# A change to a kernel

A Trainium2 kernel in raw Bass. Each change is traced through the code before it is run; then its result is given, and at the end why.

## The inputs

From the reference program:

~~~python
D_MODEL = 2048
BATCH = 1
SEQ = 512
DEPTH = 1
SGU_WIDTH = D_MODEL
SGU_GROUPS = 8
SGU_GROUP_DIM = SGU_WIDTH // SGU_GROUPS
SGU_CHUNK = 128
GLA_HEADS = 4
GLA_KEY_WIDTH = D_MODEL // 2
GLA_VALUE_WIDTH = D_MODEL
GLA_HEAD_K = GLA_KEY_WIDTH // GLA_HEADS
GLA_HEAD_V = GLA_VALUE_WIDTH // GLA_HEADS
GLA_GATE_RANK = 16
GLA_GATE_TEMP = 16.0
GLA_CHUNK = 64
PEER_HEADS = 8
PEER_N_KEYS = 128
PEER_N_EXPERTS = PEER_N_KEYS * PEER_N_KEYS
PEER_QUERY_DIM = 256
PEER_HALF = PEER_QUERY_DIM // 2
PEER_TOPK = 16
PEER_TOKEN_BLOCK = 64
EPS = 1e-6
IN_SPLIT_SIZES = (SGU_WIDTH, SGU_WIDTH,
                  GLA_KEY_WIDTH, GLA_KEY_WIDTH,
                  GLA_VALUE_WIDTH, GLA_VALUE_WIDTH,
                  GLA_GATE_RANK,
                  D_MODEL, D_MODEL)
IN_WIDTH = sum(IN_SPLIT_SIZES)
kernel_name = "hybrid_sgu_gla_peer_block"
_drawn_inputs = setup_inputs
def setup_inputs(seed: int = 0) -> dict:
    key = jax.random.key(seed)
    ks = jax.random.split(key, 20)
    f32 = jnp.float32
    L, D = DEPTH, D_MODEL
    def nrm(k, shape, scale):
        return jax.random.normal(k, shape, f32) * scale
    return {
        "x": jax.random.normal(ks[0], (BATCH, SEQ, D), f32),
        "g_mix": 1.0 + nrm(ks[1], (L, D), 0.02),
        "w_in": nrm(ks[2], (L, D, IN_WIDTH), D ** -0.5),
        "w_s": nrm(ks[3], (L, SGU_GROUPS, SGU_CHUNK, SGU_CHUNK), SGU_CHUNK ** -0.5),
        "b_s": 1.0 + nrm(ks[4], (L, SGU_GROUPS, SGU_CHUNK), 0.02),
        "ln_v_g": 1.0 + nrm(ks[5], (L, SGU_WIDTH), 0.02),
        "ln_v_b": nrm(ks[6], (L, SGU_WIDTH), 0.02),
        "w_alpha_up": nrm(ks[7], (L, GLA_GATE_RANK, GLA_KEY_WIDTH), GLA_GATE_RANK ** -0.5),
        "b_alpha": nrm(ks[8], (L, GLA_KEY_WIDTH), 0.02),
        "gla_norm_g": 1.0 + nrm(ks[9], (L, GLA_HEAD_V), 0.02),
        "w_branch_a": nrm(ks[10], (L, SGU_WIDTH, D), SGU_WIDTH ** -0.5),
        "w_branch_b": nrm(ks[11], (L, GLA_VALUE_WIDTH, D), GLA_VALUE_WIDTH ** -0.5),
        "w_out": nrm(ks[12], (L, D, D), D ** -0.5),
        "g_ffn": 1.0 + nrm(ks[13], (L, D), 0.02),
        "w_query": nrm(ks[14], (L, D, PEER_HEADS * PEER_QUERY_DIM), D ** -0.5),
        "sub_keys": nrm(ks[15], (L, PEER_HEADS, 2, PEER_N_KEYS, PEER_HALF), PEER_HALF ** -0.5),
        "expert_u": nrm(ks[16], (L, PEER_N_EXPERTS, D), D ** -0.5),
        "expert_v": nrm(ks[17], (L, PEER_N_EXPERTS, D), D ** -0.5),
        "g_final": 1.0 + nrm(ks[18], (D,), 0.02),
    }
def setup_inputs(seed=0):
    import zlib
    import numpy as np
    out = dict(_drawn_inputs(seed))
    spreads = {}
    factors = {'g_mix': 3.481,
     'b_s': 8.0,
     'ln_v_g': 8.0,
     'ln_v_b': 8.0,
     'b_alpha': 8.0,
     'gla_norm_g': 8.0,
     'g_ffn': 8.0,
     'w_query': 6.018,
     'sub_keys': 6.024,
     'expert_u': 6.629,
     'expert_v': 5.993,
     'g_final': 2.841}
    for name, (base, spread) in spreads.items():
        noise = np.random.default_rng([zlib.crc32(name.encode()), seed]).standard_normal(out[name].shape)
        drawn = base * np.exp(spread * noise) if base else spread * noise
        out[name] = __import__('jax').numpy.asarray(drawn.astype(out[name].dtype))
    for name, factor in factors.items():
        out[name] = (out[name] * factor).astype(out[name].dtype)
    return out
~~~

## The kernel

This version passes the check below. Parts that the changes do not touch are left out, as marked.

~~~python
from contextlib import ExitStack, contextmanager
import concourse.bass as bass
from concourse import mybir
F32 = mybir.dt.float32
F32R = mybir.dt.float32r
U32 = mybir.dt.uint32
BF16 = mybir.dt.bfloat16
ALU = mybir.AluOpType
ACT = mybir.ActivationFunctionType
AX_X = mybir.AxisListType.X
P = 128
T = 512
D = 2048
TT = T // P
KT = D // P
BW = 512
NB = D // BW
HEADS = 4
DK, DV = 256, 512
DT = DK // P
CHUNK = 64
NCH = T // CHUNK
GROUPS = 8
RANK = 16
# ... lines 25 to 29 left out
EPS = 1e-6
GATE_TEMP = 16.0
LOWEST = -3.4e38
WTOK = 8
STAGE_TOK = 64
# ... lines 35 to 41 stand in the diff
        self.base, self.k, self.total = start, 0, 0
    def next(self, by=1):
        self.k += by
        self.total += by
        return self.base + self.k
    def now(self, off=0):
        return self.base + (self.k + off)
def positions():
    unit, acc, evac, found = 0, 0, [1] * 4, {}
    for name, units, accs, reads in (
            ("alow", 1, 0, (1, 0, 0, 0)), ("v", KT, 3 * NB, (NB,) * 4), ("gates", 2 * KT, 0, (KT, KT, 0, 0)),
            ("spatial", KT, 0, (KT // 2, KT // 2, 0, 0)),
            ("attention", 12 * HEADS, 6 * HEADS, (3 * HEADS,) * 4),
# ... lines 55 to 59 left out
        found[name] = {"unit": unit, "acc": acc, "evac": list(evac)}
        unit, acc, evac = unit + units, acc + accs, [e + r for e, r in zip(evac, reads)]
    assert unit == N_UNITS
    return found
AT = positions()
@contextmanager
def repeat(eng, n, *counts):
    with eng.Fori(0, n) as i:
        starts = [(c.base, c.k, c.total) for c, _ in counts]
        for c, per in counts:
            c.base, c.k = i * per + (c.base + c.k), 0
        yield i
        for (c, per), (_, _, total) in zip(counts, starts):
            assert c.total - total == per, (c.total - total, per)
    for (c, per), (base, k, total) in zip(counts, starts):
        c.base, c.k, c.total = base + (k + n * per), 0, total + n * per
def program(nc, x, weights, g_mix, g_ffn, g_final, w_s_t, b_s, ln_g, ln_b, w_up, b_alpha, norm_g,
            keys_t, out):
    with ExitStack() as ctx:
        place = [nc.sbuf_base + 31 & ~31]
        def at(name, shape, dtype, offset):
            return nc.alloc_sbuf_tensor_at(name, shape, dtype, offset=offset)
        def room(kilobytes):
            start = place[0]
            place[0] += int(kilobytes * 1024)
            return start
        x_high = at("x_high", [P, KT, T], F32R, room(32))
        x_low = at("x_low", [P, KT, T], F32R, room(32))
# ... lines 88 to 115 left out
        balpha = c("balpha", [P, HEADS * DT])
# ... lines 117 to 125 left out
        head_inv = c("head_inv", [P, TT])
        var = c("var", [P, TT])
        var_root = c("var_root", [P, TT])
        var_inv = c("var_inv", [P, TT])
        bn = c("bn", [P, TT, NB, 6])
# ... lines 131 to 137 stand in the diff
        lng = c("lng", [P, D])
        lnb = c("lnb", [P, D])
        bs = c("bs", [P, GROUPS, P])
        ws = c("ws", [P, GROUPS, P])
        vstage = c("vstage", [P, TT, 2 * P])
        ws_stage = c("ws_stage", [P, P])
        sgu_act = c("sgu_act", [P, 2, T])
        sgu_sum = c("sgu_sum", [P, T])
        c = Region(kept, end)
# ... lines 147 to 157 stand in the diff
        merged = c("merged", [P, KT, T])
        gate_in = c("gate_in", [P, 2, T])
        gate_mul = c("gate_mul", [P, T])
        c = Region(region_c, end)
        skeys = c("skeys", [P, 2 * PH, KEYS])
        q_t = c("q_t", [P, 2, T])
        scores = c("scores", [P, 2, T])
# ... lines 165 to 175 left out
        act_out = at("act_out", [P, 2, T], F32, end - 4096)
# ... lines 177 to 184 left out
        idx1_t = c("idx1_t", [P, T])
        idx2_t = c("idx2_t", [P, T])
        gate_rest = c("gate_rest", [P, T])
        gate_rest2 = c("gate_rest2", [P, T])
        gate_parts = c("gate_parts", [P, 3, T], BF16)
# ... lines 190 to 194 left out
        act_in = at("act_in", [P, 2, EG, T], F32, region_b)
        gates_in = at("gates_in", [P, 2, EG, T], F32, region_b + 16 * 1024)
        a_high = at("a_high", [P, 2, EG, T], F32R, region_c)
        a_low = at("a_low", [P, 2, EG, T], F32R, region_c + 16 * 1024)
        gfin = at("gfin", [P, D], F32, region_c + 32 * 1024)
        assert region_c + 40 * 1024 <= end - 4096
        bank = [ctx.enter_context(nc.psum_tensor(f"bank{b}", [P, BW], F32)) for b in range(8)]
        gates_dram = nc.dram_tensor("gates_dram", (2 * KT, P, T), F32).ap()
        act_dram = nc.dram_tensor("act_dram", (ETILES, P, T), F32).ap()
        retrieved_dram = nc.dram_tensor("retrieved_dram", (ETILES, P, T), F32).ap()
        def sem(name):
            return ctx.enter_context(nc.semaphore(name))
# ... lines 207 to 211 left out
        evac = [sem(f"evac{b}") for b in range(4)]
# ... lines 213 to 231 left out
        sgu_done = sem("sgu_done")
        gates_out = [sem("gates_out0"), sem("gates_out1")]
        wup_staged = sem("wup_staged")
        z_done = sem("z_done")
        soft_done = sem("soft_done")
# ... lines 237 to 242 stand in the diff
        att_kept = sem("att_kept")
        state_mm = sem("state_mm")
        state_done = sem("state_done")
        o_mm = sem("o_mm")
        o_done = sem("o_done")
# ... lines 248 to 273 left out
        def _(sp):
            for t in range(TT):
                sp.dma_start(xa[:, t, :], x[t * P:(t + 1) * P, :]).then_inc(x_in[t], 16)
            unit = Count()
            for u in range(3):
                n = unit.next()
# ... lines 280 to 282 left out
            with repeat(sp, (N_UNITS - 3) // 2, (unit, 2)) as i:
                for slot in (1, 0):
                    n = unit.next()
                    sp.wait_ge(low_done, n - 2)
                    src = weights[bass.ds(i * 2 + (4 - slot), 1)].rearrange("a p n -> (a p) n")
                    sp.dma_start(raw[:, slot, :], src).then_inc(raw_in[slot], 16)
        @block.gpsimd
        def _(pool):
            step = Count()
            def then(ins):
                ins.then_inc(pool_step, 1)
                pool.wait_ge(pool_step, step.next())
            nc.gpsimd.iota(iota[:], pattern=[[1, KEYS]], base=0, channel_multiplier=0,
                           allow_small_or_imprecise_dtypes=True)
            nc.gpsimd.iota(iota16[:], pattern=[[1, TOPK]], base=0, channel_multiplier=0,
                           allow_small_or_imprecise_dtypes=True)
            then(nc.gpsimd.memset(ident[:], 0.0))
            nc.gpsimd.affine_select(out=ident[:], in_=ident[:], compare_op=ALU.not_equal, fill=1.0, base=0,
                                    pattern=[[-1, P]], channel_multiplier=1).then_inc(const_made, 1)
            then(nc.gpsimd.memset(scan_keep[:], 1.0))
            nc.gpsimd.memset(scan_keep[:].rearrange("p (n c) -> p n c", c=CHUNK)[:, :, 0:1], 0.0)
# ... lines 304 to 312 stand in the diff
                                    channel_multiplier=-1).then_inc(const_made, 1)
            unit = Count()
            def low_part(slot):
                pool.wait_ge(high_done, unit.next())
# ... lines 317 to 319 left out
            with repeat(pool, (N_UNITS - 1) // 2, (unit, 2)):
# ... lines 321 to 323 left out
        def _(act):
            step = Count()
            unit, slot = Count(), 0
            slot_in = [Count(), Count()]
            turns = Count()
            def then(ins):
                ins.then_inc(act_step, 1)
                act.wait_ge(act_step, step.next())
            def high_part(first=False):
                nonlocal slot
                n = unit.next()
                if not first:
# ... lines 336 to 339 left out
            def units(n):
                return [(unit, n), (slot_in[0], 8 * n), (slot_in[1], 8 * n)]
# ... lines 342 to 346 left out
            def square_sum(t, part, start, stop):
                nc.scalar.activation(xb[:, t, start:stop], xa[:, t, start:stop], ACT.Square,
                                     accum_out=squares[:, part, t:t + 1]).then_inc(sq_done, 1)
            for b in range(4):
# ... lines 351 to 357 stand in the diff
            for t in range(TT):
                act.wait_ge(x_in[t], 16)
                square_sum(t, 0, 0, D - BW)
                square_sum(t, 1, D - BW, D)
            act.wait_ge(ms_done, 1)
            nc.scalar.activation(norm_root[:], norm_ms[:], ACT.Sqrt).then_inc(root_done, 1)
            high_part(first=True)
            high_part(first=True)
            act.wait_ge(const_in, 16 * N_CONST)
            high_turned(lambda k: gmix[:, k:k + 1])
            act.wait_ge(unit_done, 1)
            nc.scalar.activation(alow_t[0:RANK, :], bank[0][0:RANK, :], ACT.Copy).then_inc(evac[0], 1)
            high_part()
            start = AT["v"]
            acc, done = Count(start["acc"]), Count(start["unit"])
            with repeat(act, NB, *units(4), (acc, 3), (done, 4)) as nb:
                for kg in range(4):
                    now = done.next()
                    if kg == 3:
                        for t in range(TT):
                            if t < TT - 1:
                                act.wait_ge(acc_done, acc.next())
                            else:
                                act.wait_ge(unit_done, now)
                            nc.scalar.activation(xa[:, t, bass.ds(nb * BW, BW)], bank[t][:],
# ... lines 383 to 387 left out
            done = Count(start["unit"])
            read = [Count(start["evac"][j]) for j in range(2)]
            stored = [Count(), Count()]
            def gate_unit(j, index, first):
                high_part()
                act.wait_ge(unit_done, done.next())
                if not first:
                    act.wait_ge(gates_out[j], stored[j].now())
                nc.scalar.activation(sgu_act[:, j, :], bank[j][:], ACT.Sigmoid).then_inc(evac[j], 1)
                act.wait_ge(evac[j], read[j].next())
                stored[j].next(16)
                dst = gates_dram[index] if isinstance(index, int) else gates_dram[
                    bass.ds(index, 1)].rearrange("a p n -> (a p) n")
# ... lines 401 to 403 left out
            with repeat(act, KT - 1, *units(2), (done, 2), (read[0], 1), (read[1], 1), (stored[0], 16),
# ... lines 405 to 407 left out
            for j in range(2):
                act.wait_ge(gates_out[j], stored[j].now())
            done, used = Count(AT["spatial"]["unit"]), Count()
            def u_unit(j, first):
                high_part()
                act.wait_ge(unit_done, done.next())
                if not first:
                    act.wait_ge(sgu_done, used.next())
                nc.scalar.activation(sgu_act[:, j, :], bank[j][:], ACT.Gelu).then_inc(evac[j], 1)
            for j in range(2):
                u_unit(j, True)
# ... lines 419 to 430 stand in the diff
                for dt in range(DT):
                    bias = balpha[:, bass.ds(h * DT + dt, 1)]
                    tmp = k_inv[:, dt, :]
                    then(nc.scalar.activation(tmp, bank[6 + dt][:], ACT.Abs, bias=bias))
                for dt in range(DT):
                    tmp = k_inv[:, dt, :]
                    ins = nc.scalar.activation(tmp, tmp, ACT.Exp, scale=-1.0)
                then(ins)
                for dt in range(DT):
                    tmp = k_inv[:, dt, :]
# ... lines 441 to 444 left out
                act.wait_ge(cum_done, head)
                nc.scalar.activation(q_dec[:], k_end[:], ACT.Exp, scale=1.0 / GATE_TEMP)
                nc.scalar.activation(k_inv[:], k_end[:], ACT.Exp,
# ... lines 448 to 450 left out
                now = done.next()
                for t in range(TT):
                    if t < TT - 1:
                        act.wait_ge(acc_done, acc.next())
                    else:
                        act.wait_ge(unit_done, now)
                    nc.scalar.activation(vals[:, t, :], bank[t][:], ACT.Copy).then_inc(evac[t], 1)
# ... lines 458 to 463 left out
                act.wait_ge(ke_turned, head)
                for dt in range(DT):
                    ins = nc.scalar.activation(
                        k_end_t[:, :, dt * P:(dt + 1) * P],
# ... lines 468 to 471 left out
                def o_tile(t):
                    o = bank[5 - t % 2]
                    act.wait_ge(o_mm, tiles.next())
                    nc.scalar.activation(silu_out[:, 0, :], o[:], ACT.Square,
                                         accum_out=head_squares[:, t:t + 1])
                    nc.scalar.activation(xb[:, t, bass.ds(h * DV, DV)], o[:], ACT.Copy).then_inc(o_done, 1)
                    act.wait_ge(o_done, tiles.now())
# ... lines 479 to 487 stand in the diff
                now = done.next()
                def silu(t):
                    if t < TT - 1:
                        act.wait_ge(acc_done, acc.next())
                    else:
                        act.wait_ge(unit_done, now)
                    if t >= 2:
                        act.wait_ge(y_done, silu_used.now(t + 1))
                    nc.scalar.activation(silu_out[:, t % 2, :], bank[t][:], ACT.Silu).then_inc(evac[t], 1)
                o_tile(3)
                act.wait_ge(head_ms_done, head)
# ... lines 499 to 503 left out
            act.wait_ge(sgu_done, KT)
# ... lines 505 to 507 left out
            def load_gate(index, slot, wait):
                if wait:
                    act.wait_ge(evac[slot], read[slot].next())
                src = gates_dram[index] if isinstance(index, int) else gates_dram[
                    bass.ds(index, 1)].rearrange("a p n -> (a p) n")
                act.dma_start(gate_in[:, slot, :], src).then_inc(gate_loaded[slot], 16)
            act.wait_ge(y_done, HEADS * TT)
# ... lines 515 to 518 left out
            read = [Count(AT["merge_spatial"]["evac"][j]) for j in range(2)]
            with repeat(act, KT // 2, *units(2), (read[0], 1), (read[1], 1)) as i:
# ... lines 521 to 524 left out
            with repeat(act, KT // 2 - 1, *units(2), (read[0], 1), (read[1], 1)) as i:
# ... lines 526 to 535 left out
            with repeat(act, 2 * (NB - 1), *units(2)):
# ... lines 537 to 549 left out
            done, scans, used = Count(AT["query"]["unit"]), Count(), Count()
            def query_head(first):
# ... lines 552 to 555 left out
                for p in range(2):
                    act.wait_ge(scored, scans.next())
                    if not first:
# ... lines 559 to 561 left out
            with repeat(act, PH - 1, *units(2), (done, 2), (scans, 2), (used, 2)):
                query_head(False)
            start = AT["experts"]
            done = Count(start["unit"])
            read = [Count(start["evac"][j]) for j in range(2)]
            stored = [Count(), Count()]
            steps = Count(1)
            def expert_unit(j, index, first=False):
                high_part()
                act.wait_ge(unit_done, done.next())
                if not first:
                    act.wait_ge(act_stored[j], stored[j].now())
                nc.scalar.activation(act_out[:, j, :], bank[j][:], ACT.Gelu).then_inc(evac[j], 1)
                act.wait_ge(evac[j], read[j].next())
                stored[j].next(16)
                dst = act_dram[index] if isinstance(index, int) else act_dram[
                    bass.ds(index, 1)].rearrange("a p n -> (a p) n")
                act.dma_start(dst, act_out[:, j, :]).then_inc(act_stored[j], 16)
            def experts(n):
                return [*units(n), (done, n), (read[0], n // 2), (read[1], n // 2), (stored[0], 8 * n),
                        (stored[1], 8 * n)]
            def gate_step(j, token):
                act.wait_ge(step_mm, steps.next())
                for half in range(2):
                    where = stage[:, :, bass.ds(token + 4 * half, 4)] if not isinstance(
                        token, int) else stage[:, :, token + 4 * half:token + 4 * half + 4]
                    ins = nc.scalar.activation(
                        where.rearrange("p i t -> p t i"),
                        bank[4 + 2 * j + half][:].rearrange("p (t i) -> p t i", i=P), ACT.Copy)
                ins.then_inc(step_out, 1)
            def pairs(n, index, then_do=None):
                with repeat(act, n, *experts(2)) as i:
# ... lines 594 to 606 left out
            def stage_units(s, first=False, last=False):
                index = s * STAGE_UNITS + LEAD
                if not first:
                    act.wait_ge(stage_out, kept_stages.now())
# ... lines 611 to 615 left out
                act.wait_ge(step_out, steps.now(1))
                index = index + STAGE_TOK // WTOK
                for n in range(STAGE_UNITS - STAGE_TOK // WTOK):
# ... lines 619 to 624 left out
                    elif last:
                        if n == PIECES:
                            act.wait_ge(stage_out, kept_stages.now())
# ... lines 628 to 631 left out
            def load_pair(group, slot):
                for dram, tile in ((act_dram, act_in), (retrieved_dram, gates_in)):
                    src = dram[group * EG:(group + 1) * EG] if isinstance(group, int) else dram[
                        bass.ds(group * EG, EG)]
# ... lines 636 to 642 left out
            n_stages = T // STAGE_TOK
            stage_units(0, first=True)
            with repeat(act, n_stages - 2, *experts(STAGE_UNITS), (steps, STAGE_TOK // WTOK),
# ... lines 646 to 660 left out
            for j in range(2):
                act.wait_ge(act_stored[j], stored[j].now())
# ... lines 663 to 666 left out
            with repeat(act, n_groups // 2 - 2, *units(8), (products, 2), (lows, 2)) as i:
# ... lines 668 to 691 left out
        def _(dve):
            step = Count()
            turns, xh = Count(), Count()
            def then(ins):
                ins.then_inc(dve_step, 1)
                dve.wait_ge(dve_step, step.next())
            def norm_rows(k):
                dve.wait_ge(sq_done, 2 * TT * (k + 1))
                then(nc.vector.tensor_tensor(squares_sum[:], squares[:, 0, :], squares[:, 1, :], ALU.add))
                nc.vector.tensor_scalar(norm_ms[:], squares_sum[:], 1.0 / D, EPS, ALU.mult,
# ... lines 702 to 704 left out
                for t in range(TT):
                    nc.vector.tensor_scalar(xb[:, t, :], xa[:, t, :], norm_inv[:, t:t + 1], None,
                                            ALU.mult).then_inc(normed, 1)
            def low_turned(gain):
                for k in range(KT):
                    dve.wait_ge(xh_done, xh.next())
                    nc.vector.scalar_tensor_tensor(
                        out=x_low[:, k, :], in0=bank[4 + k % 4][:], scalar=gain(k),
                        in1=x_high[:, k, :].bitcast(F32), op0=ALU.mult, op1=ALU.subtract).then_inc(xl_done, 1)
            norm_rows(0)
            low_turned(lambda k: gmix[:, k:k + 1])
            read = [Count(AT["v"]["evac"][t]) for t in range(TT)]
            with repeat(dve, NB, (step, 1), *[(read[t], 1) for t in range(TT)]) as nb:
                for t in range(TT):
                    dve.wait_ge(evac[t], read[t].next())
                    ins = nc.vector.bn_stats(bn[:, t, bass.ds(nb, 1), :].rearrange("p a s -> p (a s)"),
                                             xa[:, t, bass.ds(nb * BW, BW)])
# ... lines 722 to 728 left out
            for t in range(TT):
                ins = nc.vector.tensor_scalar(xa[:, t, :], xa[:, t, :], mean_var[:, t, 0:1], var_inv[:, t:t + 1],
                                              ALU.subtract, ALU.mult)
            then(ins)
            read = [Count(AT["spatial"]["evac"][j]) for j in range(2)]
            mixes, products = Count(), Count()
            dve.wait_ge(const_made, 2)
            def over_tokens(ap, n):
                return ap.unsqueeze(1).to_broadcast([P, TT, n])
            with repeat(dve, GROUPS, (mixes, 2), (products, 2), (read[0], 1), (read[1], 1), (step, 3)) as g:
                nc.vector.tensor_copy(ws_stage[:], ws[:, bass.ds(g, 1), :].rearrange("p a t -> p (a t)"))
                then(nc.vector.tensor_tensor(vstage[:], xa[:, :, bass.ds(g * (2 * P), 2 * P)],
                                             over_tokens(lng[:, bass.ds(g * (2 * P), 2 * P)], 2 * P), ALU.mult))
                nc.vector.tensor_tensor(vstage[:], vstage[:],
                                        over_tokens(lnb[:, bass.ds(g * (2 * P), 2 * P)], 2 * P),
                                        ALU.add).then_inc(vstage_done, 1)
                for j in range(2):
                    dve.wait_ge(mixed, mixes.next())
                    then(nc.vector.tensor_tensor(
                        sgu_sum[:].rearrange("p (t c) -> p t c", c=P),
                        bank[4 + j][:].rearrange("p (t c) -> p t c", c=P),
                        bs[:, bass.ds(g, 1), :].to_broadcast([P, TT, P]), ALU.add))
                    dve.wait_ge(evac[j], read[j].next())
                    nc.vector.tensor_tensor(
                        xa[:, :, bass.ds(g * (2 * P) + j * P, P)],
                        sgu_sum[:].rearrange("p (t c) -> p t c", c=P),
                        sgu_act[:, j, :].rearrange("p (t c) -> p t c", c=P), ALU.mult).then_inc(sgu_done, 1)
                    dve.wait_ge(sgu_done, products.next())
            nc.vector.memset(att_t[:], 0.0)
            start = AT["attention"]
# ... lines 759 to 769 stand in the diff
                                                  0.0, ALU.add, ALU.min)
                then(ins)
                then(nc.vector.tensor_tensor(q_dec[:], q_dec[:], k_inv[:], ALU.subtract))
                for dt in range(DT):
                    ins = nc.vector.tensor_tensor_scan(k_end[:, dt, :], scan_keep[:], q_dec[:, dt, :], 0.0,
# ... lines 775 to 781 stand in the diff
                for dt in range(DT):
                    dve.wait_ge(unit_done, done.next())
                    read[dt].next()
                    nc.vector.tensor_tensor(k_inv[:, dt, :], bank[dt][:], k_inv[:, dt, :],
                                            ALU.mult).then_inc(evac[dt], 1)
                    dve.wait_ge(evac[dt], read[dt].now())
# ... lines 788 to 794 stand in the diff
                    read[2 + dt].next()
# ... lines 796 to 813 stand in the diff
                dve.wait_ge(o_done, tiles.now(TT))
                nc.vector.tensor_scalar(head_ms[:], head_squares[:], 1.0 / DV, EPS, ALU.mult,
                                        ALU.add).then_inc(head_ms_done, 1)
                dve.wait_ge(head_rooted, head)
                then(nc.vector.reciprocal(head_inv[:], head_root[:]))
                for t in range(TT):
                    tiles.next()
                    dve.wait_ge(evac[t], read[t].next())
                    nc.vector.scalar_tensor_tensor(
                        out=xb[:, t, bass.ds(h * DV, DV)], in0=xb[:, t, bass.ds(h * DV, DV)],
                        scalar=head_inv[:, t:t + 1], in1=silu_out[:, t % 2, :], op0=ALU.mult,
                        op1=ALU.mult).then_inc(y_done, 1)
# ... lines 826 to 831 left out
            done = Count(AT["merge_spatial"]["unit"])
            loads = [Count(), Count()]
            with repeat(dve, KT // 2, (done, 2), (loads[0], 16), (loads[1], 16)) as i:
                for j in range(2):
                    dve.wait_ge(unit_done, done.next())
                    dve.wait_ge(gate_loaded[j], loads[j].next(16))
                    nc.vector.tensor_tensor(merged[:, bass.ds(i * 2 + j, 1), :].rearrange("p a t -> p (a t)"),
                                            bank[j][:], gate_in[:, j, :], ALU.mult).then_inc(evac[j], 1)
            low_turned(lambda k: normg[:, k % (DV // P):k % (DV // P) + 1])
            read = [Count(AT["merge_attention"]["evac"][j]) for j in range(2)]
            merges = Count()
            with repeat(dve, KT // 2, (merges, 2), (done, 2), (loads[0], 16), (loads[1], 16), (read[0], 1),
                        (read[1], 1)) as i:
                for j in range(2):
                    dve.wait_ge(unit_done, done.next())
                    dve.wait_ge(gate_loaded[j], loads[j].next(16))
                    nc.vector.tensor_tensor(gate_mul[:], bank[j][:], gate_in[:, j, :],
                                            ALU.mult).then_inc(evac[j], 1)
                    dve.wait_ge(evac[j], read[j].next())
                    tile = merged[:, bass.ds(i * 2 + j, 1), :].rearrange("p a t -> p (a t)")
# ... lines 852 to 858 left out
            done, acc = Count(start["unit"]), Count(start["acc"])
            dve.wait_ge(x_again, 16)
            with repeat(dve, NB, (done, 4), (acc, 3)) as nb:
                for t in range(TT):
# ... lines 863 to 866 left out
                    where = xa[:, t, bass.ds(nb * BW, BW)]
# ... lines 868 to 891 left out
            with repeat(dve, PH, (scans, 2), (step, 13)) as h:
                for p in range(2):
# ... lines 894 to 896 left out
                    nc.vector.tensor_copy(
                        all_i[:, :, p, bass.ds(h, 1), :].rearrange("p t a k -> p t (a k)"),
                        top_i[:, :, p, :]).then_inc(topped, 1)
                for t in range(TT):
                    ins = nc.vector.tensor_tensor(
                        cand[:, t, :].rearrange("p (a b) -> p a b", b=TOPK),
                        top_v[:, t, 0, :].unsqueeze(2).to_broadcast([P, TOPK, TOPK]),
                        top_v[:, t, 1, :].unsqueeze(1).to_broadcast([P, TOPK, TOPK]), ALU.add)
# ... lines 905 to 907 left out
                nc.vector.tensor_copy(all_best[:, :, bass.ds(h, 1), :].rearrange("p t a k -> p t (a k)"), best[:])
                nc.vector.tensor_copy(all_pos[:, :, bass.ds(h, 1), :].rearrange("p t a k -> p t (a k)"), pos[:])
# ... lines 910 to 913 left out
            nc.vector.tensor_tensor(best_v, best_v,
                                    peer_sum[:, 0, :].unsqueeze(2).to_broadcast([P, TT * PH, TOPK]),
# ... lines 916 to 920 left out
            for t in range(TT):
                for p in range(2):
                    then(nc.vector.tensor_tensor(onehot16[:], iota16[:].unsqueeze(1).to_broadcast([P, P, TOPK]),
                                                 pos_f[:, p, t, :].unsqueeze(2).to_broadcast([P, P, TOPK]),
                                                 ALU.is_equal))
                    then(nc.vector.tensor_tensor(
                        picked[:].rearrange("p (h k) a -> p h k a", k=TOPK),
                        onehot16[:].rearrange("p (h k) a -> p h k a", k=TOPK),
                        all_i[:, t, p, :, :].unsqueeze(2).to_broadcast([P, PH, TOPK, TOPK]), ALU.mult))
# ... lines 930 to 933 left out
            nc.vector.tensor_tensor(best_v, best_v,
                                    peer_sum[:, 1, :].unsqueeze(2).to_broadcast([P, TT * PH, TOPK]),
                                    ALU.mult).then_inc(slots_done, 1)
# ... lines 937 to 956 left out
            def product(slot):
                dve.wait_ge(pair_in[slot], pairs[slot].next(32))
                nc.vector.tensor_tensor(act_in[:, slot, :, :], act_in[:, slot, :, :], gates_in[:, slot, :, :],
                                        ALU.mult).then_inc(product_done, 1)
# ... lines 961 to 965 left out
            done, acc = Count(start["unit"]), Count(start["acc"])
# ... lines 967 to 981 left out
            with repeat(dve, ETILES // EG // 2 - 1, (done, 2 * NB), (acc, 6 * NB), (pairs[0], 32),
# ... lines 983 to 988 left out
            for t in range(TT):
# ... lines 990 to 992 left out
                nc.vector.tensor_scalar(norm_ms[:, t:t + 1], squares_sum[:, t:t + 1], 1.0 / D, EPS, ALU.mult,
# ... lines 994 to 996 left out
                nc.vector.scalar_tensor_tensor(out=xb[:, t, :], in0=xa[:, t, :], scalar=norm_inv[:, t:t + 1],
                                               in1=gfin[:], op0=ALU.mult, op1=ALU.mult).then_inc(normed, 1)
        @block.tensor
        def _(pe):
            unit, slot = Count(), 0
            free = [Count() for _ in range(4)]
            filled = Count()
            def weights_ready():
                pe.wait_ge(low_done, unit.next())
            def column(b, tile_waits=None):
                nonlocal slot
                weights_ready()
                pe.wait_ge(evac[b], free[b].next())
                for k in range(KT):
                    if tile_waits is not None:
                        pe.wait_ge(xl_done, tile_waits * KT + k + 1)
                    w = slice(k * P, (k + 1) * P)
# ... lines 1014 to 1019 left out
            def block_unit(kg, refill=None, pause=lambda n: None):
# ... lines 1021 to 1023 left out
                for t in range(TT):
                    if kg == 0:
                        pe.wait_ge(evac[t], free[t].next())
                    for kk in range(4):
# ... lines 1028 to 1030 left out
                        x_t, w = slice(t * P, (t + 1) * P), slice(kk * BW, (kk + 1) * BW)
                        for left, right, first, last in ((x_high, high, k == 0, False), (x_high, low, False, False),
                                                         (x_low, high, False, k == KT - 1)):
                            ins = nc.tensor.matmul(bank[t][:], left[:, k, x_t], right[:, slot, w], start=first,
# ... lines 1035 to 1043 left out
            def banks(n):
                return [(free[b], n) for b in range(4)]
            refills = Count()
            def turn(src):
                base = refills.now()
                for k in range(KT):
                    if k >= 4:
                        pe.wait_ge(xl_done, base + k - 3)
# ... lines 1052 to 1060 left out
            with repeat(pe, NB, (unit, 4), *banks(1)):
                for kg in range(4):
                    block_unit(kg)
            with repeat(pe, KT, (unit, 2), (free[0], 1), (free[1], 1)):
# ... lines 1065 to 1067 left out
            def u_group(first):
                group = groups.next()
                for j in range(2):
# ... lines 1071 to 1073 left out
                    if not first:
                        pe.wait_ge(sgu_done, mixes.next())
                    for t in range(TT):
                        ins = nc.tensor.matmul(bank[4 + j][:, t * P:(t + 1) * P], vstage[:, t, j * P:(j + 1) * P],
                                               ws_stage[:], start=True, stop=True)
                    ins.then_inc(mixed, 1)
# ... lines 1080 to 1090 stand in the diff
                ins.then_inc(z_done, 1)
                for kg in range(1, 4):
                    block_unit(kg)
                column(0)
                column(1)
                column(2)
                pe.wait_ge(k_done, head)
                for dt in range(DT):
                    for t in range(TT):
                        ins = nc.tensor.transpose(bank[4 + dt][:, t * P:(t + 1) * P],
# ... lines 1101 to 1153 stand in the diff
            column(0, tile_waits=1)
            column(1)
            with repeat(pe, KT // 2 - 1, *column_pair):
                column(0)
                column(1)
            refills = Count(2 * KT)
            pe.wait_ge(y_done, HEADS * TT)
# ... lines 1161 to 1163 left out
            with repeat(pe, KT // 2 - 1, *column_pair):
# ... lines 1165 to 1168 left out
            with repeat(pe, NB - 1, (unit, 4), *banks(1)):
# ... lines 1170 to 1176 left out
            def query_head(h, first):
                column(0, tile_waits=4 if first else None)
                column(1)
                for p in range(2):
                    pe.wait_ge(evac[p], free[p].now(1))
                    if not first:
                        pe.wait_ge(scores_done, scans.next())
                    for t in range(TT):
                        k = skeys[:, p, :] if first else skeys[:, bass.ds(h * 2 + p, 1), :].rearrange(
# ... lines 1186 to 1190 left out
            with repeat(pe, PH - 1, *column_pair, (scans, 2)) as h:
                query_head(h + 1, False)
            with repeat(pe, LEAD // 2, *column_pair):
# ... lines 1194 to 1213 left out
            with repeat(pe, T // STAGE_TOK, (unit, STAGE_UNITS), (free[0], STAGE_UNITS // 2),
                        (free[1], STAGE_UNITS // 2), (made, spt), (outs, spt)):
                with repeat(pe, spt // 2, *column_pair, (made, 2), (outs, 2)):
# ... lines 1217 to 1219 left out
                with repeat(pe, (STAGE_UNITS - spt) // 2, *column_pair):
# ... lines 1221 to 1223 left out
            with repeat(pe, ETILES // EG // 2, (unit, 2 * NB), *banks(2 * NB), (lows, 2)):
                for g in range(2):
                    pe.wait_ge(al_done, lows.next())
                    for db in range(NB):
                        weights_ready()
                        for t in range(TT):
                            pe.wait_ge(evac[t], free[t].next())
                            for e in range(EG):
                                a_t, w = slice(t * P, (t + 1) * P), slice(e * BW, (e + 1) * BW)
# ... lines 1233 to 1240 left out
_CONSTS = ("g_mix", "g_ffn", "g_final", "w_s_t", "b_s", "ln_g", "ln_b", "w_up", "b_alpha", "norm_g", "keys_t")
def kernel(**inputs):
# ... lines 1243 to 1253 left out
    for name, n in (("u", D), ("v", D), ("q", HEADS * DK), ("k", HEADS * DK), ("vals", HEADS * DV),
                    ("r", HEADS * DV), ("alow", RANK), ("gate_a", D), ("gate_b", D)):
# ... lines 1256 to 1261 left out
    for h in range(HEADS):
        stream += [blocks(part("vals", h * DV, DV)), columns(part("k", h * DK, DK)),
                   columns(part("q", h * DK, DK)), blocks(part("r", h * DV, DV))]
# ... lines 1265 to 1269 left out
    arrays = {
        "x": a["x"][0],
        "weights": np.concatenate(stream),
        "g_mix": a["g_mix"][0].reshape(KT, P).T,
        "g_ffn": a["g_ffn"][0].reshape(KT, P).T,
        "g_final": a["g_final"],
        "w_s_t": a["w_s"][0].transpose(2, 0, 1),
# ... lines 1277 to 1286 left out
    ins = {name: nc.dram_tensor(name, value.shape, mybir.dt.from_np(value.dtype), kind="ExternalInput").ap()
           for name, value in arrays.items()}
# ... lines 1289 to 1292 left out
~~~

## The check

Each version is built for the chip and then run in the instruction-level simulator with its race detector on. The run must end, and the outputs must be finite and agree with the reference within bounds. A version can fail by a data race, a semaphore race, a deadlock, NaN or inf, wrong values, a read of memory that it has not written, or a refusal by the build. The simulator fills memory that was never written with NaN and refuses most reads of bytes that still belong to an earlier tile. The race detector takes semaphore waits and drains, with what follows from them, as order. Queue order serves between TensorE's matmuls and transposes, except in the row-tile case below; on another engine it does not order a compute instruction's write after an earlier compute instruction's read, whatever the distance. It also counts as data races, when nothing orders them, two engines on one PSUM bank and 32-partition quadrant, reads included; two matmuls from different row tiles of one tiling mode into one bank and quadrant; and two Pool instructions in which different Q7 cores both read or both write the same 16 partitions, the cores being counted from each operand's start partition. A wait on an engine's compute instruction covers its earlier compute instructions. Most reads of SBUF or PSUM bytes last written under another tensor's name are refused, padding included.

## Change 1, to the kernel above

~~~diff
--- before.py
+++ after.py
@@ -35,7 +35,7 @@
 LEAD = 16
 STAGE_UNITS = (ETILES - LEAD) // (T // STAGE_TOK)
 PIECES = 4
-N_CONST = 9
+N_CONST = 8
 N_UNITS = 1 + KT + 2 * KT + KT + HEADS * (2 * 2 + 4 + 4) + 4 * KT + ETILES + ETILES
 class Count:
     def __init__(self, start=0):
@@ -131,7 +131,6 @@
         mean_var = c("mean_var", [P, TT, 2])
         c = Region(region_c, end)
         alow_t = c("alow_t", [P, T])
-        wup = c("wup", [P, HEADS * DK])
         scan_keep = c("scan_keep", [P, T])
         att_keep = c("att_keep", [P, P])
         kept = c.at
@@ -147,11 +146,14 @@
         k_inv = c("k_inv", [P, DT, T])
         k_end = c("k_end", [P, DT, T])
         q_dec = c("q_dec", [P, DT, T])
+        q_in = c("q_in", [P, DT, T])
         vals = c("vals", [P, TT, DV])
         k_end_t = c("k_end_t", [P, TT, DK])
         att_t = c("att_t", [P, TT, P])
         state = c("state", [P, DT, DV])
         decay = c("decay", [P, DT, NCH])
+        k_decay = c("k_decay", [P, DT, NCH])
+        q_decay = c("q_decay", [P, DT, NCH])
         wup_stage = c("wup_stage", [P, DK])
         silu_out = c("silu_out", [P, 2, DV])
         c = Region(region_c, end)
@@ -237,6 +239,7 @@
         cum_done = sem("cum_done")
         exps_done = sem("exps_done")
         k_done = sem("k_done")
+        q_done = sem("q_done")
         ke_turned = sem("ke_turned")
         ke_done = sem("ke_done")
         att_done = sem("att_done")
@@ -304,9 +307,6 @@
             then(nc.gpsimd.memset(att_keep[:], 1.0))
             then(nc.gpsimd.affine_select(out=att_keep[:], in_=att_keep[:], compare_op=ALU.is_ge, fill=0.0,
                                          base=0, pattern=[[1, P]], channel_multiplier=-1))
-            second = att_keep[:, CHUNK:P]
-            then(nc.gpsimd.affine_select(out=second, in_=second, compare_op=ALU.is_ge, fill=0.0, base=-CHUNK,
-                                         pattern=[[0, CHUNK]], channel_multiplier=1))
             pool.wait_ge(const_in, 16 * N_CONST)
             nc.gpsimd.affine_select(out=ws[:], in_=ws[:], compare_op=ALU.is_ge, fill=0.0, base=0,
                                     pattern=[[0, GROUPS], [1, P]],
@@ -351,7 +351,7 @@
                 act.sem_inc(evac[b], 1)
             act.sem_inc(step_out, 2)
             for dst, src in ((gmix[:], g_mix), (gffn[:], g_ffn), (normg[:], norm_g), (balpha[:], b_alpha),
-                             (wup[0:RANK, :], w_up), (ws[:], w_s_t),
+                             (ws[:], w_s_t),
                              (lng[:], ln_g.partition_broadcast(P)), (lnb[:], ln_b.partition_broadcast(P)),
                              (bs[:].rearrange("p g t -> p (g t)"), b_s.partition_broadcast(P))):
                 act.dma_start(dst, src).then_inc(const_in, 16)
@@ -419,12 +419,14 @@
             with repeat(act, KT // 2 - 1, *units(2), (done, 2), (used, 2)):
                 for j in range(2):
                     u_unit(j, False)
+            act.wait_ge(sgu_done, KT)
             start = AT["attention"]
             done, acc = Count(start["unit"]), Count(start["acc"])
             heads, silu_used, tiles = Count(), Count(-2), Count()
             with repeat(act, HEADS, *units(12), (done, 12), (acc, 6), (heads, 1), (silu_used, TT),
                         (tiles, TT), (step, 3)) as h:
                 head = heads.next()
+                act.dma_start(wup_stage[0:RANK, :], w_up[:, bass.ds(h * DK, DK)]).then_inc(wup_staged, 16)
                 high_part()
                 done.next()
                 act.wait_ge(z_done, head)
@@ -479,9 +481,9 @@
                 done.next()
                 high_part()
                 o_tile(0)
+                o_tile(1)
                 done.next()
                 high_part()
-                o_tile(1)
                 o_tile(2)
                 done.next()
                 high_part()
@@ -759,11 +761,9 @@
             done, heads, states = Count(start["unit"]), Count(), Count()
             read = [Count(start["evac"][t]) for t in range(TT)]
             tiles = Count()
-            with repeat(dve, HEADS, (done, 12), (heads, 1), (states, NCH - 1), (tiles, TT),
-                        *[(read[t], 3) for t in range(TT)], (step, 3)) as h:
+            with repeat(dve, HEADS, (done, 12), (heads, 1), (states, TT - 1), (tiles, TT),
+                        *[(read[t], 3) for t in range(TT)], (step, 6)) as h:
                 head = heads.next()
-                nc.vector.tensor_copy(wup_stage[0:RANK, :],
-                                      wup[0:RANK, bass.ds(h * DK, DK)]).then_inc(wup_staged, 1)
                 dve.wait_ge(soft_done, head)
                 for dt in range(DT):
                     ins = nc.vector.tensor_scalar(q_dec[:, dt, :], bank[6 + dt][:], balpha[:, bass.ds(h * DT + dt, 1)],
@@ -775,7 +775,13 @@
                                                        ALU.mult, ALU.add)
                 ins.then_inc(cum_done, 1)
                 dve.wait_ge(exps_done, head)
-                nc.vector.tensor_copy(decay[:], q_dec[:].rearrange("p d (n c) -> p d n c", c=CHUNK)[:, :, :, CHUNK - 1])
+                then(nc.vector.tensor_copy(decay[:], q_dec[:].rearrange(
+                    "p d (n c) -> p d n c", c=CHUNK)[:, :, :, CHUNK - 1]))
+                in_pairs = [tile[:].rearrange("p d (t b) -> p (d t) b", b=2) for tile in (decay, k_decay, q_decay)]
+                nc.vector.memset(q_decay[:], 1.0)
+                then(nc.vector.tensor_copy(k_decay[:], decay[:]))
+                nc.vector.tensor_tensor(in_pairs[1][:, :, 0], in_pairs[0][:, :, 0], in_pairs[0][:, :, 1], ALU.mult)
+                then(nc.vector.tensor_copy(in_pairs[2][:, :, 1], in_pairs[0][:, :, 0]))
                 done.next(4)
                 for t in range(TT):
                     read[t].next()
@@ -788,7 +794,7 @@
                     ins = nc.vector.tensor_tensor(
                         k_end[:, dt, :].rearrange("p (n c) -> p n c", c=CHUNK),
                         k_inv[:, dt, :].rearrange("p (n c) -> p n c", c=CHUNK),
-                        decay[:, dt, :].unsqueeze(2).to_broadcast([P, NCH, CHUNK]), ALU.mult)
+                        k_decay[:, dt, :].unsqueeze(2).to_broadcast([P, NCH, CHUNK]), ALU.mult)
                 ins.then_inc(k_done, 1)
                 for dt in range(DT):
                     dve.wait_ge(unit_done, done.next())
@@ -796,18 +802,24 @@
                     nc.vector.scalar_tensor_tensor(out=q_dec[:, dt, :], in0=bank[2 + dt][:], scalar=float(DK) ** -0.5,
                                                    in1=q_dec[:, dt, :], op0=ALU.mult,
                                                    op1=ALU.mult).then_inc(evac[2 + dt], 1)
+                    dve.wait_ge(evac[2 + dt], read[2 + dt].now())
+                    ins = nc.vector.tensor_tensor(
+                        q_in[:, dt, :].rearrange("p (n c) -> p n c", c=CHUNK),
+                        q_dec[:, dt, :].rearrange("p (n c) -> p n c", c=CHUNK),
+                        q_decay[:, dt, :].unsqueeze(2).to_broadcast([P, NCH, CHUNK]), ALU.mult)
+                ins.then_inc(q_done, 1)
                 dve.wait_ge(att_done, head)
                 nc.vector.memset(wait_at[:], 0.0)
                 nc.vector.copy_predicated(att_t[:], att_keep[:].bitcast(U32).unsqueeze(1).to_broadcast([P, TT, P]),
                                           bank[4][:].rearrange("p (t c) -> p t c", c=P)).then_inc(att_kept, 1)
-                for n in range(NCH - 1):
+                for n in range(TT - 1):
                     dve.wait_ge(state_mm, states.next())
                     for dt in range(DT):
                         if n == 0:
                             ins = nc.vector.tensor_copy(state[:, dt, :], bank[6 + dt][:])
                         else:
                             ins = nc.vector.scalar_tensor_tensor(
-                                out=state[:, dt, :], in0=state[:, dt, :], scalar=decay[:, dt, n:n + 1],
+                                out=state[:, dt, :], in0=state[:, dt, :], scalar=k_decay[:, dt, 2 * n:2 * n + 1],
                                 in1=bank[6 + dt][:], op0=ALU.mult, op1=ALU.add)
                     ins.then_inc(state_done, 1)
                 done.next(4)
@@ -1080,11 +1092,12 @@
             u_group(True)
             with repeat(pe, GROUPS - 1, (unit, 2), (free[0], 1), (free[1], 1), (groups, 1), (mixes, 2)):
                 u_group(False)
-            heads, states, o_tiles = Count(), Count(), Count()
-            with repeat(pe, HEADS, (unit, 12), *banks(3), (heads, 1), (states, NCH - 1), (o_tiles, TT)):
+            heads, states, o_tiles, stages = Count(), Count(), Count(), Count()
+            with repeat(pe, HEADS, (unit, 12), *banks(3), (heads, 1), (states, TT - 1), (o_tiles, TT),
+                        (stages, 16)):
                 head = heads.next()
                 block_unit(0)
-                pe.wait_ge(wup_staged, head)
+                pe.wait_ge(wup_staged, stages.next(16))
                 for dt in range(DT):
                     ins = nc.tensor.matmul(bank[6 + dt][:], wup_stage[0:RANK, dt * P:(dt + 1) * P],
                                            alow_t[0:RANK, :], start=True, stop=True)
@@ -1101,53 +1114,47 @@
                                                   k_end[:, dt, t * P:(t + 1) * P], ident[:])
                 ins.then_inc(ke_turned, 1)
                 column(3)
-                def scores_of_pairs():
+                def pair_scores():
                     pe.wait_ge(ke_done, head)
-                    for dt in range(DT):
-                        pe.wait_ge(evac[2 + dt], free[2 + dt].now(dt_after[dt]))
+                    pe.wait_ge(q_done, head)
                     for t in range(TT):
+                        first = slice(t * P, t * P + CHUNK)
+                        second = slice(t * P + CHUNK, (t + 1) * P)
                         for dt in range(DT):
-                            ins = nc.tensor.matmul(bank[4][:, t * P:(t + 1) * P], k_inv[:, dt, t * P:(t + 1) * P],
-                                                   q_dec[:, dt, t * P:(t + 1) * P], start=(dt == 0),
-                                                   stop=(dt == DT - 1))
+                            nc.tensor.matmul(bank[4][0:CHUNK, t * P:(t + 1) * P], k_inv[:, dt, first],
+                                             q_in[:, dt, t * P:(t + 1) * P], start=(dt == 0), stop=(dt == DT - 1))
+                        for dt in range(DT):
+                            ins = nc.tensor.matmul(bank[4][CHUNK:P, t * P + CHUNK:(t + 1) * P], k_inv[:, dt, second],
+                                                   q_dec[:, dt, second], start=(dt == 0), stop=(dt == DT - 1))
                     ins.then_inc(att_done, 1)
-                def chunk(n):
-                    t, half = n // 2, n % 2
-                    half_rows = slice(half * CHUNK, (half + 1) * CHUNK)
+                def pair_output(t):
                     o = bank[5 - t % 2]
-                    if n == 0:
+                    if t == 0:
                         pe.wait_ge(att_kept, head)
-                    if half == 0:
-                        if t >= 2:
-                            pe.wait_ge(o_done, o_tiles.now(-1))
-                        o_tiles.next()
-                        if n == 0:
-                            for c in range(2):
-                                nc.tensor.matmul(o[c * CHUNK:(c + 1) * CHUNK, :],
-                                                 att_t[:, 0, c * CHUNK:(c + 1) * CHUNK], vals[:, 0, :],
-                                                 start=True, stop=(c == 0))
-                        else:
-                            nc.tensor.matmul(o[:], att_t[:, t, :], vals[:, t, :], start=True, stop=False)
-                    if n > 0:
+                    if t >= 2:
+                        pe.wait_ge(o_done, o_tiles.now(-1))
+                    o_tiles.next()
+                    ins = nc.tensor.matmul(o[:], att_t[:, t, :], vals[:, t, :], start=True, stop=(t == 0))
+                    if t > 0:
                         pe.wait_ge(state_done, states.now())
                         for dt in range(DT):
-                            ins = nc.tensor.matmul(o[half_rows, :], q_dec[:, dt, n * CHUNK:(n + 1) * CHUNK],
-                                                   state[:, dt, :], start=False,
-                                                   stop=(dt == DT - 1))
-                    if half == 1:
-                        ins.then_inc(o_mm, 1)
-                    if n < NCH - 1:
-                        states.next()
-                        for dt in range(DT):
-                            ins = nc.tensor.matmul(bank[6 + dt][:], k_end_t[half_rows, t, dt * P:(dt + 1) * P],
-                                                   vals[half_rows, t, :], start=True, stop=True)
-                        ins.then_inc(state_mm, 1)
-                dt_after = [1, 1]
+                            ins = nc.tensor.matmul(o[:], q_in[:, dt, t * P:(t + 1) * P], state[:, dt, :],
+                                                   start=False, stop=(dt == DT - 1))
+                    ins.then_inc(o_mm, 1)
+                def pair_state(t):
+                    states.next()
+                    for dt in range(DT):
+                        ins = nc.tensor.matmul(bank[6 + dt][:], k_end_t[:, t, dt * P:(dt + 1) * P], vals[:, t, :],
+                                               start=True, stop=True)
+                    ins.then_inc(state_mm, 1)
                 def pause(place):
                     if place == 0:
-                        scores_of_pairs()
-                    elif 2 <= place < 2 + NCH:
-                        chunk(place - 2)
+                        pair_scores()
+                    elif place in (2, 4, 6, 8):
+                        t = place // 2 - 1
+                        pair_output(t)
+                        if t < TT - 1:
+                            pair_state(t)
                 for kg in range(4):
                     block_unit(kg, pause=lambda n: pause(3 * kg + n))
             column_pair = [(unit, 2), (free[0], 1), (free[1], 1)]
~~~

### Trace

1. Hunks in order.
- `N_CONST` goes 9 to 8.
- `wup` (4096 bytes) leaves region_c, so `kept` starts lower.
- `q_in` (4096 bytes), `k_decay` and `q_decay` (64 each) are new.
- Semaphore `q_done` is new.
- Pool drops the `second` affine_select on `att_keep`.
- The ACT constant list drops `w_up`.
- ACT waits `sgu_done` KT before attention and DMAs `wup_stage` per head, adding 16 to `wup_staged`.
- `o_tile(1)` moves before a `high_part`.
- DVE drops the `wup_stage` copy, counts states by TT - 1 and steps by 6, and builds `k_decay` and `q_decay`.
- `k_end` uses `k_decay`; `q_in` is written; the state update runs over 3 pairs.
- PE replaces `scores_of_pairs` and `chunk` with `pair_scores`, `pair_output` and `pair_state` on banks 4 to 7.

2. Constants. The list now holds gmix, gffn, normg, balpha, ws, lng, lnb and bs: eight DMAs, 128 increments, equal to 16 * 8.

3. Space, in bytes from region_c: alow_t 2048, scan_keep 2048 and att_keep 512 give `kept` = 4608. Then k_inv, k_end, q_dec and q_in take 16384 (20992), vals 8192 (29184), k_end_t 4096 (33280), att_t 2048 (35328), state 4096 (39424), three decays 192 (39616), wup_stage 1024 (40640), silu_out 4096 (44736). The printed `assert region_c + 40 * 1024 <= end - 4096` gives at least 45056, so 320 bytes remain. `Region` itself is left out; every listed size is already a multiple of 64.

4. Do the moved bytes collide with the spatial phase? There lng starts at 4608, then lnb 12800, bs 20992, ws 25088, vstage 29184, ws_stage 33280, sgu_act 33792 and sgu_sum 37888 to 39936. `wup_stage` at 39616 overlaps the tail of `sgu_sum`, written and read by DVE. The DMA is issued after `act.wait_ge(sgu_done, KT)`, and the 16th increment sits on the last product, which reads `sgu_sum`. `memset(att_t)` lands on ws_stage and sgu_act; PE's reads finished before `mixed`, and DVE has waited `sgu_done` through `products`. Ordered. Can that ACT wait block? The last u units already have their high parts, so PE and DVE need nothing further from ACT.

5. `wup_stage` across heads. Head 1: the DMA brings `wup_staged` to 16 and PE waits `stages.next(16)` = 16. Head 2 waits 32, head 4 waits 64; the repeat entry `(stages, 16)` agrees. Can the second DMA overwrite bytes PE still reads? ACT passed `act.wait_ge(z_done, head)` in the previous trip, and `z_done` sits on the matmuls that read the stage. Hence one DMA at most is in flight on the semaphore, which avoids the shared-count hazard the Trainium skill describes in "DMA: Bandwidth & Descriptors". Only rows 0:RANK are written and read. The source `w_up[:, h*DK : +DK]` is 16 by 256, as is the destination.

6. DVE decays. `then(copy decay)` waits. `memset(q_decay)` and `then(copy k_decay)`: the wait covers both. The even product writes `k_decay`, then `then(copy q_decay odd)` waits and covers it. That makes three added `then`s: 3 + 3 = 6, matching `(step, 6)`. The views "p d (t b) -> p (d t) b" are [P, 8, 2], and d's stride 8 equals 4 * 2, so the merge is regular.
Values: k_decay even = d0*d1, odd = d1; q_decay even = 1, odd = d0. First-chunk keys must decay through both chunks by the end of a pair, and second-chunk keys through their own: right.

7. `q_in`. The q multiply increments evac[2 + dt]; the new wait asks `read[2 + dt].now()`. Per head, `read[t].next()` for vals and `read[2 + dt].next()` give base + 2, reached by the vals copy and then this multiply. The r block's evacuation is third and cannot arrive earlier, because PE refills the bank only after the second. The broadcast multiply then reads a finished q_dec. `q_done` on dt = 1 covers dt = 0, and PE waits `q_done` head, which also replaces the removed evac waits.

8. Scores, t = 0. The first group writes bank 4 rows 0:64, columns 0:128, from k_inv first half (K = 128, M = 64) and q_in. The second writes rows 64:128, columns 64:128, from q_dec. Do their start flags clear a partial sum? By the Trainium skill's "PSUM — Partial Sum Buffer", a start clears the whole bank in the written quadrants only. The first group uses quadrants 0 and 1, the second 2 and 3, and each group ends its two matmuls before the next start. All matmuls use K = 128, so no row tiles differ. Output starts at partitions 0 and 64 are legal column tiles.

9. Rows 64:128 of columns 0:64 in each pair are not written by scores, yet `copy_predicated` reads all of bank 4. Is that unwritten memory? `nc.tensor.transpose(bank[4 + dt][:, t * P:(t + 1) * P], ...)` filled all of bank 4 earlier in the same head, and clearing bits leaves data. The mask `att_keep` is now column >= row over 128, so these cells are false and att_t keeps its memset zero there. The upper-right block, now kept, holds q*d0*exp(cum) times the inverse key: the cross-chunk score. The mask agrees with the dropped Pool select.

10. Outputs. t = 0 writes bank 5 after `att_kept`; ACT's earlier transpose reads of bank 5 closed by `ke_done`. t = 1 writes bank 4, whose DVE read closed by `att_kept`. t = 2 waits o_done base + 1, t = 3 base + 2, from `o_tiles.now(-1)` before `next`. Matmuls with q_in add the state over all 128 rows: query factors 1 and d0 relative to the pair's start are right.

11. States. pair_state(0) raises state_mm to 1; DVE copies and raises state_done to 1. pair_output(1) waits 1, then pair_state(1) overwrites banks 6 and 7, already read. DVE's n = 1 write of `state` waits state_mm 2, which follows pair_output(1)'s reads. Its scalar `k_decay[:, dt, 2:3]` is pair 1's total decay. The last, n = 2, uses column 4; pair_output(3) waits 3. TT - 1 = 3 on both engines. The next head's overwrite of k_decay follows DVE's wait on `o_done`, which lies behind PE's state_done wait.

12. Does the order of ACT block? Outputs occur at places 2, 4, 6 and 8: r blocks 0, 1, 2, 2 under `pause(3 * kg + n)`. The calls inside `block_unit` are left out; with the old places running 2 to 9 once each, n is 0 to 2. Place 8 in block 2 needs o_tile(1). ACT now does o_tile(1) right after o_tile(0), before the next `high_part`. It needs place 4 in block 1, whose weights were prepared ahead (each high part leads by two units). o_tile(2) needs place 6 in block 2, prepared by the high part issued before o_tile(0). The following `high_part` may need block 2 finished, which needs only o_tile(0), o_tile(1) and DVE states. No cycle appears.

13. Later reuse: `gate_in` covers 32768 to 36864 (k_end_t, att_t, state), loaded after `y_done` HEADS * TT, which follows every o_done. `gate_mul` over state is written by DVE after o_done as well.

14. Weighing: nothing printed fails. The riskiest new access is the `wup_stage` DMA over old spatial bytes, closed by `act.wait_ge(sgu_done, KT)` and, per head, by the `z_done` wait. Next is the read of the unscored corner of bank 4, closed by the transposes and the mask. Remaining doubt lies in the left-out `block_unit` and `Region`. The forecast is a pass.

Verdict before the run: it passes the check (chance of passing: 85 in 100).

### Result

The version passed the check.

## Why change 1 passed

A near version read memory that it had not written, or went out of bounds:

~~~text
RuntimeError: Attempt to read data for sbuf tensor sgu_sum_88 (id: 45) accessed memory that's potentially conflicting with
  - wup_stage_100 (line 81, 
~~~

From that version to this one:

~~~diff
--- before.py
+++ after.py
@@ -420,4 +420,5 @@
                 for j in range(2):
                     u_unit(j, False)
+            act.wait_ge(sgu_done, KT)
             start = AT["attention"]
             done, acc = Count(start["unit"]), Count(start["acc"])
~~~

The riskiest edit hands `wup_stage` to a DMA on the ACT queue. In the earlier kernel DVE filled it with `nc.vector.tensor_copy(wup_stage[0:RANK, :], ...)`, after its own spatial products and their `sgu_done` waits.

From region_c, `sgu_sum` occupies bytes 37888 to 39936 and `wup_stage` 39616 to 40640, so 320 bytes per partition are shared. `sgu_sum` is written and read by DVE in all 16 spatial products. ACT finishes its last `u_unit` before DVE has consumed it, and without a wait it could start the DMA at once.

The added `act.wait_ge(sgu_done, KT)` holds ACT until the 16th increment, which sits on the last product reading `sgu_sum`. The near version differs only by that line, and its message names both tensors: a read of `sgu_sum` met bytes that `wup_stage` had claimed. The deciding rule comes from the check's text and the message: most reads of SBUF or PSUM bytes last written under another tensor's name are refused, and this read of `sgu_sum` was one.

Later heads are safe because ACT has passed `act.wait_ge(z_done, head)`, whose increment follows PE's reads of the stage. On a chip the early DMA could overwrite sums that DVE had yet to read on the partitions it fills, `0:RANK` (not run).

The trace in hindsight. The forecast was right. Step 4 decided it: it found the overlap of `wup_stage` with `sgu_sum` and closed it with the `sgu_done` wait, the line missing from the near version. Recounted, steps 2, 3, 5, 6 and 11 hold: 8 constants, 44736 bytes used of at least 45056, 16 per head on `wup_staged`, three added `then`s, three states per head. Step 3 rested on the left-out `Region`, and step 12 on the left-out `high_part` waits and `pause` calls; the pass settles for the simulator that the build fits and nothing blocks. The unscored corner of bank 4 in step 9 raised no refusal either.

To carry over. When a buffer's fill moves from a compute engine to a DMA on another queue, list which earlier tensors share its bytes and check that the new issuer itself waits for their last reader.
